# A change to a kernel

A Trainium2 kernel in raw Bass. Each change is traced through the code before it is run; then its result is given, and at the end why.

## The inputs

From the reference program:

~~~python
D_MODEL = 2048
BATCH = 1
SEQ = 256
DEPTH = 1
CHUNK = 64
Q_BLOCK = 128
FOX_HEADS = 8
FOX_HEAD_DIM = 128
DIFF_HEADS = 8
DIFF_QK_DIM = 64
DIFF_HEAD_DIM = 2 * DIFF_QK_DIM
ROPE_DIM = DIFF_QK_DIM // 4
ROPE_THETA = 500000.0
D_FF = 5504
CONV_WIDTH = 3
EPS = 1e-6
NEG_INF = -1e30
FOX_W = FOX_HEADS * FOX_HEAD_DIM
DIFF_W = DIFF_HEADS * DIFF_HEAD_DIM
MIX_W = FOX_W + DIFF_W
IN_COLS = 3 * FOX_W + FOX_HEADS + 3 * DIFF_W
kernel_name = "hybrid_fox_diffattn_convffn"
_drawn_inputs = setup_inputs
def setup_inputs(seed: int = 0) -> dict:
    key = jax.random.key(seed)
    ks = jax.random.split(key, 20)
    f32 = jnp.float32
    nrm = lambda k, shape, s: jax.random.normal(k, shape, f32) * s
    gain = lambda k, shape: 1.0 + 0.02 * jax.random.normal(k, shape, f32)
    return {
        "x": jax.random.normal(ks[0], (BATCH, SEQ, D_MODEL), f32),
        "norm1_g": gain(ks[1], (DEPTH, D_MODEL)),
        "w_in": nrm(ks[2], (DEPTH, D_MODEL, IN_COLS), D_MODEL ** -0.5),
        "b_forget": 3.0 + 0.5 * jax.random.normal(ks[3], (DEPTH, FOX_HEADS), f32),
        "fox_q_g": gain(ks[4], (DEPTH, FOX_HEAD_DIM)),
        "fox_k_g": gain(ks[5], (DEPTH, FOX_HEAD_DIM)),
        "diff_q_g": gain(ks[6], (DEPTH, DIFF_QK_DIM)),
        "diff_k_g": gain(ks[7], (DEPTH, DIFF_QK_DIM)),
        "lam_q1": nrm(ks[8], (DEPTH, DIFF_QK_DIM), 0.1),
        "lam_k1": nrm(ks[9], (DEPTH, DIFF_QK_DIM), 0.1),
        "lam_q2": nrm(ks[10], (DEPTH, DIFF_QK_DIM), 0.1),
        "lam_k2": nrm(ks[11], (DEPTH, DIFF_QK_DIM), 0.1),
        "diff_subln_g": gain(ks[12], (DEPTH, DIFF_HEAD_DIM)),
        "w_out": nrm(ks[13], (DEPTH, MIX_W, D_MODEL), MIX_W ** -0.5),
        "norm2_g": gain(ks[14], (DEPTH, D_MODEL)),
        "w_up": nrm(ks[15], (DEPTH, D_MODEL, 2 * D_FF), D_MODEL ** -0.5),
        "conv_w": nrm(ks[16], (DEPTH, CONV_WIDTH, 2 * D_FF), CONV_WIDTH ** -0.5),
        "conv_b": nrm(ks[17], (DEPTH, 2 * D_FF), 0.02),
        "w_down": nrm(ks[18], (DEPTH, D_FF, D_MODEL), D_FF ** -0.5),
    }
def setup_inputs(seed=0):
    import zlib
    import numpy as np
    out = dict(_drawn_inputs(seed))
    spreads = {}
    factors = {'norm1_g': 2.754,
     'fox_q_g': 8.0,
     'fox_k_g': 8.0,
     'diff_q_g': 4.749,
     'diff_k_g': 5.14,
     'lam_k1': 8.0,
     'lam_q2': 8.0,
     'diff_subln_g': 5.8,
     'norm2_g': 4.179,
     'conv_b': 4.385}
    for name, (base, spread) in spreads.items():
        noise = np.random.default_rng([zlib.crc32(name.encode()), seed]).standard_normal(out[name].shape)
        drawn = base * np.exp(spread * noise) if base else spread * noise
        out[name] = __import__('jax').numpy.asarray(drawn.astype(out[name].dtype))
    for name, factor in factors.items():
        out[name] = (out[name] * factor).astype(out[name].dtype)
    return out
~~~

## The kernel

This version passes the check below. Parts that the changes do not touch are left out, as marked.

~~~python
from contextlib import ExitStack
import numpy as np
import concourse.bass as bass
from concourse import mybir
F32 = mybir.dt.float32
F32R = mybir.dt.float32r
ALU = mybir.AluOpType
ACT = mybir.ActivationFunctionType
AX_X = mybir.AxisListType.X
P = 128
S, D, F = 256, 2048, 5504
H = 8
HD = 128
HEADS = 2 * H
M = S // P
KT = D // P
FT = F // P
QKV = 3 * HD
CHUNK, ROPE_HALF, DQK = 64, 8, 64
EPS = 1e-6
NEG = -1e30
LAMBDA_INIT = 0.2
RING = 4
PW = 1024
W0 = 2 * (QKV + H)
W1 = 2 * QKV
WARM_UP = 11
XW = 2 * S
IN_PIECES = 8 * HEADS
OUT_PIECES, UP_PIECES, DOWN_PIECES = KT * KT // 8, 2 * FT * KT // 8, FT * KT // 8
OUT0 = IN_PIECES
UP0 = OUT0 + OUT_PIECES
DOWN0 = UP0 + UP_PIECES
ALL_PIECES = DOWN0 + DOWN_PIECES
OCTET = 8
SROW = P + S
TW = 8 * 4 * ROPE_HALF
C_TRIG, C_ID, C_DM, C_FM, C_END = np.cumsum([0, 8 * ROPE_HALF, P, SROW, SROW]).tolist()
C_EARLY = C_DM + P
R_DG, R_BF, R_LAM, R_FG, R_END = np.cumsum([0, 8 * 2 * ROPE_HALF // 2, M * H, 4 * DQK, 2 * HD]).tolist()
V_G1, V_G2, V_SG, V_DQ, V_DK, V_CW, V_END = np.cumsum([0, KT, KT, 1, 1, 1, 8 * FT]).tolist()
B_T, B_S, B_O = 4, 5, 7
OUT_BANKS = [0, 1, 6, 3] + [4, 5, 0, 1] * 3
PAIR = [(h, b) for b in range(3) for h in (0, 1)] + [(0, 3)] + [(h, c - h) for c in range(4, 8) for h in (0, 1)] + [(1, 7)]
X_BEFORE = (2, 4, 5, 6, 8, 10, 12)
PAIR_END0 = PAIR.index((0, 7)) + 1
FOX_AT = dict(turn=2, scores=3, probs=5, values=6)
FOX1_AT = dict(turn=2, scores=3, probs=6, values=7)
DIFF_AT = dict(turn=2, scores=3, probs=6, values=7)
TRAIL_AT = dict(sums=1, norm=2, turn=4, hi=5, lo=6)
FORGET_AT = dict(scale=0, logits=0, exp=1, log=2, turn=3)
OUT_AT = dict(turn=1, scores=2, probs=4, values=5)
def hybrid_layer_kernel(nc, xT_d, w0_d, win_d, wrest_d, const_d, row_d, vec_d, out_d):
    c_d = nc.dram_tensor("c_scratch", (H, S), F32, kind="Internal").ap()
    with ExitStack() as ctx:
        def sb(name, cols, dt=F32, parts=P, stack=ctx):
            return stack.enter_context(nc.sbuf_tensor(name, [parts, cols], dt))
        def sem(name):
            return ctx.enter_context(nc.semaphore(name))
        ps = ctx.enter_context(nc.psum_tensor("ps", [P, 8 * 512], F32))
        raw = sb("raw", RING * PW)
        w_hi = sb("w_hi", RING * PW, F32R)
        w_lo = sb("w_lo", RING * PW, F32R)
        xT = sb("xT", KT * S)
        xs = sb("xs", KT * 2 * S, F32R)
        vec = sb("vec", V_END)
        r2bc = sb("r2bc", S)
        sqt = sb("sqt", 2 * S)
        accx = sb("accx", S)
        ones_mean = sb("ones_mean", P)
        lo_t = sb("lo_t", 2 * S)
        s_t = sb("s_t", 2 * S)
        u_t = sb("u_t", 2 * (S + 2))
        y2_t = sb("y2_t", 2 * S)
        y1_t = sb("y1_t", 2 * S)
        silu_t = sb("silu_t", S)
        a_t = sb("a_t", S)
        xu = sb("xu", 2 * S)
        ms2 = y2_t[:, S:2 * S]
        with ExitStack() as att:
            def sa(name, cols, dt=F32, parts=P):
                return sb(name, cols, dt, parts, att)
            mixed = sa("mixed", KT * 2 * S, F32R)
            hbias = sa("hbias", SROW)
            const = sa("const", C_END)
            row = sa("row", R_END)
# ... lines 87 to 112 left out
            s_sb = sa("s_sb", 2 * SROW)
            pd = sa("pd", SROW)
            pT = sa("pT", SROW)
            osq = sa("osq", S)
            on = sa("on", S)
            qkT = sa("qkT", 512)
        a_s = sb("a_s", FT * 2 * S, F32R)
        x_landed = [sem(f"x_landed{c}") for c in range(8)]
        raw_landed = [sem(f"raw_landed{s}") for s in range(RING)]
        vec_landed, conv_landed, const_landed = sem("vec_landed"), sem("conv_landed"), sem("const_landed")
        row_landed = sem("row_landed")
        c_stored, cbc_landed, cq_landed = sem("c_stored"), sem("cbc_landed"), sem("cq_landed")
        ones_set, pad_set = sem("ones_set"), sem("pad_set")
# ... lines 126 to 134 left out
        hi_ready, split_done, piece_used = sem("hi_ready"), sem("split_done"), sem("piece_used")
# ... lines 136 to 148 left out
        head_bias, z_raw = sem("head_bias"), sem("z_raw")
        xu_done, x1_done, x1hi_done, x1sq_done = sem("xu_done"), sem("x1_done"), sem("x1hi_done"), sem("x1sq_done")
        x1sum_done, h2_ready, rms2_mm, r2_ready = sem("x1sum_done"), sem("h2_ready"), sem("rms2_mm"), sem("r2_ready")
        g_lo, g_sum, g_u, g_y2, g_y1, g_y, g_silu = [sem(f"g_{n}") for n in ("lo", "sum", "u", "y2", "y1", "y", "silu")]
        v_lo, v_sum, v_u, v_y2, v_y1, v_y = [sem(f"v_{n}") for n in ("lo", "sum", "u", "y2", "y1", "y")]
        a_done, a_hi, a_lo = sem("a_done"), sem("a_hi"), sem("a_lo")
        lo_summed, tile_summed = sem("lo_summed"), sem("tile_summed")
        ou_done, o_done, stored = sem("ou_done"), sem("o_done"), sem("stored")
        def bank(b, lo=0, n=512):
            return ps[:, b * 512 + lo:b * 512 + lo + n]
        def f32(ap):
            return ap.bitcast(F32)
        def slot(t, s, n=PW, at=0):
            return t[:, s * PW + at:s * PW + at + n]
        def tile(t, i, n=S, width=S, at=0):
            return t[:, bass.ds(i * width + at, n)]
        def weave(ap):
            return ap.rearrange("p (k q) -> p q k", k=2)
        def part(t, h):
            return t.rearrange("p (k h j) -> p h k j", k=2, h=2)[:, h]
        def by_half(ap):
            return ap.rearrange("p (k j) -> p k j", k=2)
        def by_parity(ap):
            return ap.rearrange("p (j k) -> p k j", k=2)
        ident = const[:, C_ID:C_ID + P]
        block = ctx.enter_context(nc.Block())
        @block.sync
        def _(sp):
            def load_x(b):
                sp.dma_start(xT[:, b * XW:(b + 1) * XW], xT_d[:, b * XW:(b + 1) * XW]).then_inc(x_landed[b], 16)
            half = W0 // 2
            sp.dma_start(vec[:, 0:V_CW], vec_d[:, 0:V_CW]).then_inc(vec_landed, 16)
            load_x(0)
            sp.dma_start(raw[:, 0:half], w0_d[0][:, 0:half]).then_inc(w_first, 16)
            sp.dma_start(raw[:, half:W0], w0_d[0][:, half:W0]).then_inc(raw_landed[0], 16)
            for g, (h, b) in enumerate(PAIR):
                if g in X_BEFORE:
                    load_x(X_BEFORE.index(g) + 1)
                if g >= RING:
                    sp.wait_ge(split_done, g - RING + 1)
                if g and h == 0:
                    sp.dma_start(slot(raw, g % RING, W0), w0_d[b]).then_inc(raw_landed[g % RING], 16)
                if h == 1:
                    sp.dma_start(slot(raw, g % RING, W1), win_d[b * P:(b + 1) * P, :]).then_inc(raw_landed[g % RING], 16)
                if g == 9:
                    sp.dma_start(row[:, 0:R_FG], row_d[0:1, 0:R_FG].partition_broadcast(P)).then_inc(row_landed, 16)
            def in_pieces(i):
                for b in range(RING):
                    sp.wait_ge(split_done, i * RING + (b - RING + 1))
                    sp.dma_start(slot(raw, b, W1), win_d[bass.ds(i * (RING * P) + (b - 8) * P, P), :]
                                 ).then_inc(raw_landed[b], 16)
            sp.dma_start(const[:, 0:C_EARLY], const_d[:, 0:C_EARLY]).then_inc(const_landed, 16)
            with sp.Fori(4, 15) as i:
                in_pieces(i)
            sp.wait_ge(c_ready, 1)
            sp.dma_start(c_d, cT[:]).then_inc(c_stored, 16)
            sp.dma_start(row[:, R_FG:R_END], row_d[0:1, R_FG:R_END].partition_broadcast(P)).then_inc(fox_landed, 16)
            sp.dma_start(const[:, C_FM:C_FM + P], const_d[:, C_EARLY:C_EARLY + P]).then_inc(fox_landed, 16)
            in_pieces(15)
            in_pieces(16)
            sp.wait_ge(c_stored, 16)
            sp.dma_start(cbc[:], c_d.rearrange("h s -> (h s)").partition_broadcast(P)).then_inc(cbc_landed, 16)
            sp.dma_start(cq[:], c_d.rearrange("h (m p) -> p (h m)", p=P), allow_slow_non_contiguous=True
                         ).then_inc(cq_landed, 16)
            with sp.Fori(17, IN_PIECES // RING) as i:
                in_pieces(i)
            sp.dma_start(vec[:, V_CW:V_END], vec_d[:, V_CW:V_END]).then_inc(conv_landed, 16)
            with sp.Fori(IN_PIECES // RING, ALL_PIECES // RING) as i:
                for b in range(RING):
                    sp.wait_ge(split_done, i * RING + (b - RING + 1))
                    sp.dma_start(slot(raw, b), wrest_d[bass.ds(i * (RING * P) + (b - IN_PIECES) * P, P), :]
                                 ).then_inc(raw_landed[b], 16)
            for g in range(ALL_PIECES // RING * RING, ALL_PIECES):
                sp.wait_ge(split_done, g - RING + 1)
                sp.dma_start(slot(raw, g % RING), wrest_d[(g - IN_PIECES) * P:(g - IN_PIECES + 1) * P, :]
                             ).then_inc(raw_landed[g % RING], 16)
            for n in range(KT):
                sp.wait_ge(o_done, n + 1)
                sp.dma_start(out_d[n * P:(n + 1) * P, :], tile(xT, n)).then_inc(stored, 16)
            sp.wait_ge(stored, 16 * KT)
        @block.tensor
        def _(pe):
            def mm3_tokens(p, W, kt, s, k2):
                wh, wl = weave(slot(w_hi, s, W, k2 * W)), weave(slot(w_lo, s, W, k2 * W))
                for m in range(M):
                    o = bank(2 * p + m, 0, W)
                    xh = xs[:, kt * 2 * S + m * P:kt * 2 * S + (m + 1) * P]
                    xl = xs[:, kt * 2 * S + S + m * P:kt * 2 * S + S + (m + 1) * P]
                    pe.matmul(o, xh, wh, start=(kt == 0), stop=False, skip_group_check=True)
                    pe.matmul(o, xh, wl, start=False, stop=False, skip_group_check=True)
                    last = pe.matmul(o, xl, wh, start=False, stop=(kt == KT - 1), skip_group_check=True)
                return last
            def mm3_features(b, s, t, acts, start, stop):
                pe.matmul(bank(b), slot(w_hi, s, P, t * P), weave(acts), start=start, stop=False, skip_group_check=True)
                return pe.matmul(bank(b, S, S), slot(w_lo, s, P, t * P), part(acts, 0).rearrange("p k j -> p j k"),
                                 start=False, stop=stop, skip_group_check=True)
            def transposes(f, p, kind):
                pe.wait_ge(normed if kind == "fox" else rope_done, f)
                for i in range(2 * M):
                    qk, m = i // M, i % M
                    c = (p * M + m) * 2 * HD + qk * HD
                    last = pe.transpose(bank(B_T, i * P, P), qn[:, c:c + HD], ident)
                last.then_inc(tp_done, 1)
# ... lines 252 to 260 left out
            def prob_transposes(f, kind):
                pe.wait_ge(p_ready, f)
                src = s_sb if kind == "fox" else pd
                for i in range(3):
                    last = pe.transpose(bank(B_T, i * P, P), src[:, i * P:(i + 1) * P], ident)
                last.then_inc(pt_done, 1)
# ... lines 267 to 280 left out
            def out_transposes(f):
                pe.wait_ge(onorm_done, f)
                for m in range(M):
                    last = pe.transpose(bank(B_O, S + m * P, P), on[:, m * P:(m + 1) * P], ident)
                last.then_inc(oturn_done, 1)
            def forget_turn():
                pe.wait_ge(nlf_ready, 1)
                for m in range(M):
                    last = pe.transpose(ps[0:H, B_T * 512 + m * P:B_T * 512 + (m + 1) * P],
                                        z[:, 5 * M * H + m * H:5 * M * H + (m + 1) * H], ident)
                last.then_inc(c_turned, 1)
            def attention_steps(f, p, kind, b, at):
                if b == at["turn"]:
                    transposes(f, p, kind)
                if b == at["scores"]:
                    scores(f, kind)
                if b == at.get("probs"):
                    prob_transposes(f, kind)
                if b == at.get("values"):
                    values(f, p, kind)
            def projection(f, par, b):
                pe.wait_ge(split_done, f * 8 + (b + 1))
                if b == 0:
                    pe.wait_ge(evac_done, f * 4 - 4)
                for k2 in range(2):
                    last = mm3_tokens(par, QKV, 2 * b + k2, b % RING, k2)
                last.then_inc(piece_used, 1)
# ... lines 308 to 392 left out
            for n in range(4, KT):
                if n >= 6:
                    pe.wait_ge(x1_done, n - 5 if n < 8 else n - 3)
                for b in range(2):
                    g = 8 + 2 * (n - 4) + b
                    pe.wait_ge(split_done, OUT0 + g + 1)
                    for t in range(8):
                        kt = 8 * b + t
                        mxt = mixed[:, kt * 2 * S:(kt + 1) * 2 * S]
                        last = mm3_features(OUT_BANKS[n], g % RING, t, mxt, kt == 0, kt == KT - 1)
                    last.then_inc(piece_used, 1)
            def up_pair(i, first):
                for b in range(4):
                    pe.wait_ge(split_done, i * 4 + (UP0 + b + 1))
                    if b % 2 == 0 and not first:
                        pe.wait_ge(v_sum if b else g_sum, i)
                    for t in range(8):
                        kt = 8 * (b % 2) + t
                        if first and b < 2:
                            pe.wait_ge(h2_ready, kt + 1)
                        hs = xs[:, kt * 2 * S:(kt + 1) * 2 * S]
                        last = mm3_features(6 + b // 2, b, t, hs, kt == 0, kt == KT - 1)
                    last.then_inc(piece_used, 1)
                    if first and b == 1:
                        pe.wait_ge(x1sum_done, KT)
                        pe.matmul(bank(0, 0, S), ones_mean[:], accx[:, 0:S], start=True, stop=True,
                                  skip_group_check=True).then_inc(rms2_mm, 1)
            up_pair(0, True)
            with pe.Fori(1, FT) as i:
                up_pair(i, False)
            def down_piece(d, kt, s, edge=None):
                pe.wait_ge(split_done, d + (DOWN0 + 1))
                if edge == "start0":
                    pe.wait_ge(a_lo, FT - 2)
                    pe.wait_ge(r2_ready, 1)
                for n in range(OCTET):
                    if edge == "start0" and n == 6:
                        pe.wait_ge(g_sum, FT)
                        pe.wait_ge(v_sum, FT)
                    if edge == "start1":
                        pe.wait_ge(o_done, n + 1)
                    last = mm3_features(n, s, n, tile(a_s, kt, 2 * S, 2 * S),
                                        edge in ("start0", "start1"), False)
                    if edge == "lo" and n < OCTET - 1:
                        last.then_inc(lo_summed, 1)
                last.then_inc(piece_used, 1)
            def last_two(d, s, o):
                pe.wait_ge(split_done, DOWN0 + d + 2)
                for n in range(OCTET):
                    pe.wait_ge(ou_done, OCTET * o + n + 1)
                    for k in range(2):
                        kt = FT - 2 + k
                        a = a_s[:, kt * 2 * S:(kt + 1) * 2 * S]
                        ah, al = [part(a, h).rearrange("p k j -> p j k") for h in range(2)]
                        wh, wl = slot(w_hi, s + k, P, n * P), slot(w_lo, s + k, P, n * P)
                        pe.matmul(bank(n, 0, S), wh, ah, start=False, stop=False, skip_group_check=True)
                        pe.matmul(bank(n, 0, S), wh, al, start=False, stop=False, skip_group_check=True)
                        last = pe.matmul(bank(n, 0, S), wl, ah, start=False, stop=(k == 1), skip_group_check=True)
                    if n < OCTET - 1:
                        last.then_inc(tile_summed, 1)
                last.then_inc(piece_used, 2)
            for d in range(4):
                down_piece(d, d, d, "start0" if d == 0 else None)
            with pe.Fori(1, 10) as j:
                for b in range(4):
                    down_piece(j * 4 + b, j * 4 + b, b)
            down_piece(40, 40, 0, "lo")
            pe.wait_ge(a_lo, FT)
            last_two(41, 1, 0)
            down_piece(43, 0, 3, "start1")
            with pe.Fori(11, 20) as j:
                for b in range(4):
                    down_piece(j * 4 + b, j * 4 + (b - FT), b)
            for d in range(80, 84):
                down_piece(d, d - FT, d % RING, "lo" if d == 83 else None)
            last_two(84, 0, 1)
        @block.scalar
        def _(act):
            def split_hi(G, s, round_, w=PW, free=True):
                act.wait_ge(raw_landed[s], round_ * 16)
                if free:
                    act.wait_ge(piece_used, G - (RING - 1))
                act.activation(slot(w_hi, s, w), slot(raw, s, w), ACT.Copy).then_inc(hi_ready, 1)
            def x_hi(kt):
                if kt % 2 == 0:
                    act.wait_ge(x_landed[kt // 2], 16)
                act.activation(xs[:, kt * 2 * S:kt * 2 * S + S], xT[:, kt * S:(kt + 1) * S], ACT.Copy,
                               scale=vec[:, V_G1 + kt:V_G1 + kt + 1]).then_inc(xhi_ready, 1)
            def x_squares(b):
                for k in range(2):
                    if b:
                        act.wait_ge(xacc_done, 2 * b + k - 1)
                    act.activation(sqt[:, k * S:(k + 1) * S], xT[:, (2 * b + k) * S:(2 * b + k + 1) * S],
                                   ACT.Square).then_inc(xsq_done, 1)
            def evacuate(used, par, slot_, scale=True):
                act.wait_ge(piece_used, used)
                scales = [r1[:, m:m + 1] if scale else 1.0 for m in range(M)]
                for m in range(M):
# ... lines 491 to 495 left out
            def guess_rsqrt(y, x, x_ready, ln_done, guess, count):
                act.wait_ge(x_ready, count)
                act.activation(y, x, ACT.Ln).then_inc(ln_done, 1)
                act.wait_ge(ln_done, count)
                act.activation(y, y, ACT.Exp, scale=-0.5).then_inc(guess, 1)
            def copy_qkT(f, kind):
                act.wait_ge(tp_done, f)
                if kind == "fox":
                    act.activation(qkT[:], bank(B_T), ACT.Copy).then_inc(qkT_ready, 1)
                    return
                act.activation(qkT[:, 0:S], bank(B_T, 0, S), ACT.Copy, scale=qsc[:])
                act.activation(qkT[:, S:2 * S], bank(B_T, S, S), ACT.Copy).then_inc(qkT_ready, 1)
# ... lines 508 to 532 left out
            def out_sums(f):
                act.wait_ge(pv_done, f)
                for m in range(M):
                    last = act.activation(osq[:, m * P:(m + 1) * P], bank(B_O, m * P, P), ACT.Square,
                                          accum_out=oss[:, m:m + 1])
                last.then_inc(osq_done, 1)
            def out_guess(f):
                guess_rsqrt(org[:], oms[:], ors_in, ors_ln, ors_guess, f)
# ... lines 541 to 549 left out
            def trailing_steps(f, b):
                if b == TRAIL_AT["sums"]:
                    out_sums(f - 1)
                if b == TRAIL_AT["norm"]:
                    out_guess(f - 1)
                if b == TRAIL_AT["hi"]:
                    mix_hi(f - 1, "diff")
# ... lines 557 to 567 left out
            def head_norm(f, kind):
                n = 4 if kind == "fox" else 8
                guess_rsqrt(rsg[:, 0:n], ss2[:, 0:n], rstd_in, rstd_ln, rstd_guess, f)
            def split_next(f, b, w=W1):
                split_hi(f * 8 + (b + 4), b % RING, f * 2 + (2 + b // 4), w)
# ... lines 573 to 586 left out
            def first_pair(g):
                h, b = PAIR[g]
                if h == 0:
                    for kt in (2 * b, 2 * b + 1):
                        x_hi(kt)
                split_hi(g, g % RING, 1 + g // RING, W1 if h else W0, free=g >= RING)
# ... lines 593 to 668 left out
            def x1_parts(n, par, first=False):
                if not first:
                    act.wait_ge(x1sum_done, n - 1)
                act.wait_ge(x1_done, n + 1)
                act.activation(part(tile(xs, n, 2 * S, 2 * S), 0), by_parity(tile(xT, n)), ACT.Copy,
                               scale=tile(vec, n, 1, 1, V_G2)).then_inc(x1hi_done, 1)
                act.activation(sqt[:, par * S:(par + 1) * S], tile(xT, n), ACT.Square).then_inc(x1sq_done, 1)
# ... lines 676 to 678 left out
            def out_split(g):
                split_hi(OUT0 + g, g % RING, OUT0 // RING + 1 + g // RING)
# ... lines 681 to 694 left out
            def conv_tap2(i, gate):
                u, y2, off = (0, 0, 0) if gate else (S + 2, S, 4)
                act.wait_ge(g_u if gate else v_u, i + 1)
                act.activation(y2_t[:, y2:y2 + S], u_t[:, u + 2:u + 2 + S], ACT.Identity,
                               scale=tile(vec, i, 1, 8, V_CW + off + 2), bias=tile(vec, i, 1, 8, V_CW + off + 3)
                               ).then_inc(g_y2 if gate else v_y2, 1)
            def copy_lo(i, b, gate, first):
                if not first:
                    act.wait_ge(g_sum if gate else v_sum, i)
                lo = 0 if gate else S
                act.activation(lo_t[:, lo:lo + S], bank(6 + (not gate), S, S), ACT.Copy).then_inc(g_lo if gate else v_lo, 1)
            def act_hi(i):
                act.wait_ge(a_done, i + 1)
                act.activation(part(tile(a_s, i, 2 * S, 2 * S), 0), by_half(a_t[:]), ACT.Copy).then_inc(a_hi, 1)
# ... lines 709 to 733 left out
            for s in range(4):
                split_hi(DOWN0 + s + 4, s, DOWN0 // RING + 2)
                if s == 0:
                    conv_tap2(FT - 1, False)
                if s == 1:
                    act_hi(FT - 1)
            with act.Fori(1, 20) as j:
                for b in range(4):
                    split_hi(j * 4 + (DOWN0 + b + 4), b, j + (DOWN0 // RING + 2))
            for s in (80, 81):
                split_hi(DOWN0 + s + 4, s % RING, (DOWN0 + s + 4) // RING + 1)
        @block.vector
        def _(dve):
            def split_lo(G, s, w=PW):
                dve.wait_ge(hi_ready, G + 1)
                dve.tensor_tensor(slot(w_lo, s, w), slot(raw, s, w), f32(slot(w_hi, s, w)),
                                  ALU.subtract).then_inc(split_done, 1)
            def x_lo(kt):
                dve.wait_ge(xhi_ready, kt + 1)
                c = kt * 2 * S
                dve.scalar_tensor_tensor(out=xs[:, c + S:c + 2 * S], in0=xT[:, kt * S:(kt + 1) * S],
                                         scalar=vec[:, V_G1 + kt:V_G1 + kt + 1], in1=f32(xs[:, c:c + S]),
                                         op0=ALU.mult, op1=ALU.subtract).then_inc(xs_ready, 1)
            def newton(out, x, y, t, guess, count, sq_done, half_done, done):
                dve.wait_ge(guess, count)
                dve.tensor_tensor(t, y, y, ALU.mult).then_inc(sq_done, 1)
                dve.wait_ge(sq_done, count)
                dve.scalar_tensor_tensor(out=t, in0=x, scalar=-0.5, in1=t, op0=ALU.mult, op1=ALU.mult).then_inc(half_done, 1)
                dve.wait_ge(half_done, count)
                dve.scalar_tensor_tensor(out=out, in0=t, scalar=1.5, in1=y, op0=ALU.add, op1=ALU.mult).then_inc(done, 1)
            def head_squares(f, kind):
                n = 4 if kind == "fox" else 8
                dve.wait_ge(evac_done, f * 4 - 2)
                dve.tensor_reduce(ss[:, 0:n], sq[:].rearrange("p (n w) -> p n w", w=2 * M * HD // n), AX_X,
                                  ALU.add).then_inc(sumsq_done, 1)
# ... lines 769 to 847 left out
            def out_stats(f):
                dve.wait_ge(osq_done, f)
                dve.scalar_tensor_tensor(out=oms[:], in0=oss[:], scalar=1.0 / HD, in1=tile(le, f % 2, M, M), op0=ALU.mult,
                                         op1=ALU.add).then_inc(ors_in, 1)
            def norm_o(f):
                newton(ors[:], oms[:], org[:], onm[:], ors_guess, f, ors_sq, ors_half, ors_done)
                dve.wait_ge(ors_done, f)
                for m in range(M):
                    last = dve.tensor_scalar(on[:, m * P:(m + 1) * P], bank(B_O, m * P, P), ors[:, m:m + 1], None, ALU.mult)
                last.then_inc(onorm_done, 1)
# ... lines 858 to 878 left out
            def z_part(i):
                return z[:, i * M * H:(i + 1) * M * H]
            def before_split(f, kind, b, at, trail=False):
                if b == at["scores"]:
                    row_maxima(f, kind)
                if b == at["scores"] + 1:
                    normalise(f, kind)
                if trail and b == TRAIL_AT["lo"]:
                    mix_lo(f - 1, "diff")
# ... lines 888 to 908 left out
            def mean_square_x():
                dve.wait_ge(xmean_mm, 1)
                dve.tensor_scalar(rms_in[:], bank(B_S + 1, 0, M), EPS, None, ALU.add).then_inc(r1_in, 1)
                dve.wait_ge(r1_in, 1)
                dve.tensor_scalar(eps_q[:], rms_in[:], DQK * EPS, None, ALU.mult).then_inc(eps_ready, 1)
            def rms_x():
                newton(r1[:], rms_in[:], r1g[:], nt1[:], r1_guess, 1, r1_sq, r1_half, r1_ready)
            def lam():
                dve.wait_ge(lam_exp, 1)
                dve.tensor_tensor(lams[:, 0:1], lams[:, 3:4], lams[:, 2:3], ALU.subtract).then_inc(par_step, 1)
                dve.wait_ge(par_step, 1)
                dve.tensor_scalar(lams[:, 1:2], lams[:, 0:1], -LAMBDA_INIT, None, ALU.add).then_inc(lam_ready, 1)
# ... lines 921 to 928 left out
            def forget_log():
                dve.wait_ge(z_ln, 1)
                dve.tensor_tensor(z_part(5), z_part(4), z_part(0), ALU.subtract).then_inc(nlf_ready, 1)
            def forget_sums():
                dve.wait_ge(c_turned, 1)
                dve.tensor_tensor_scan(cT[:], ones_row[:], ps[0:H, B_T * 512:B_T * 512 + S], 0.0, ALU.mult,
                                       ALU.add).then_inc(c_ready, 1)
            def split_next(f, b, w=W1):
                split_lo(f * 8 + (b + 4), b % RING, w)
            def forget_steps(b):
                if b == FORGET_AT["logits"]:
                    forget_logits()
                if b == FORGET_AT["turn"]:
                    forget_sums()
# ... lines 943 to 1038 left out
            def x1_tile(n, b, par):
                u = by_half(xu[:, par * S:(par + 1) * S])
                dve.tensor_tensor(u, by_parity(bank(b, S, S)), by_half(tile(xT, n)), ALU.add).then_inc(xu_done, 1)
                dve.wait_ge(xu_done, n + 1)
                dve.tensor_tensor(by_half(tile(xT, n)), by_parity(bank(b, 0, S)), u, ALU.add).then_inc(x1_done, 1)
            def x1_lo(n):
                dve.wait_ge(x1hi_done, n + 1)
                xst = tile(xs, n, 2 * S, 2 * S)
                dve.scalar_tensor_tensor(out=part(xst, 1), in0=by_parity(tile(xT, n)), scalar=tile(vec, n, 1, 1, V_G2),
                                         in1=part(f32(xst), 0), op0=ALU.mult,
                                         op1=ALU.subtract).then_inc(h2_ready, 1)
# ... lines 1050 to 1054 left out
            def out_split(g):
                split_lo(OUT0 + g, g % RING)
            def out_tile(n):
                if n >= 4:
                    dve.wait_ge(piece_used, OUT0 + 2 * n + 2)
                x1_tile(n, OUT_BANKS[n], n % 2)
# ... lines 1061 to 1097 left out
            def gate_times_value(i):
                dve.wait_ge(v_y, i + 1)
                dve.wait_ge(g_silu, i + 1)
                dve.tensor_tensor(a_t[:], silu_t[:], y1_t[:, S:2 * S], ALU.mult).then_inc(a_done, 1)
            def act_lo(i):
                dve.wait_ge(a_hi, i + 1)
                ast = tile(a_s, i, 2 * S, 2 * S)
                dve.tensor_tensor(part(ast, 1), by_half(a_t[:]), part(f32(ast), 0), ALU.subtract).then_inc(a_lo, 1)
            def up_frame(i, first):
                for b in range(4):
# ... lines 1108 to 1113 left out
                    if b == 1:
                        if first:
                            dve.wait_ge(rms2_mm, 1)
                            dve.tensor_scalar(ms2[:], bank(0, 0, S), EPS, None, ALU.add).then_inc(r2_in, 1)
                            newton(r2bc[:], ms2[:], sqt[:, 0:S], sqt[:, S:2 * S], r2_guess, 1, r2_sq, r2_half, r2_ready)
                        sum_halves(i, True, first)
# ... lines 1120 to 1128 left out
                split_lo(DOWN0 + s + 4, s)
                if s == 0:
                    conv_taps(FT - 1, False)
                    gate_times_value(FT - 1)
                if s == 1:
                    act_lo(FT - 1)
            def add_lows(o):
                for n in range(OCTET):
                    t = OCTET * o + n
                    if n < OCTET - 1:
                        dve.wait_ge(lo_summed, (OCTET - 1) * o + n + 1)
                    else:
                        dve.wait_ge(piece_used, DOWN0 + FT * (o + 1) - 2)
                    x = by_half(xT[:, t * S:(t + 1) * S])
                    dve.tensor_tensor(x, by_parity(bank(n, S, S)), x, ALU.add).then_inc(ou_done, 1)
            def add_highs(o):
                for n in range(OCTET):
                    t = OCTET * o + n
                    if n < OCTET - 1:
                        dve.wait_ge(tile_summed, (OCTET - 1) * o + n + 1)
                    else:
                        dve.wait_ge(piece_used, DOWN0 + FT * (o + 1))
                    x = by_half(xT[:, t * S:(t + 1) * S])
                    dve.tensor_tensor(x, by_parity(bank(n, 0, S)), x, ALU.add).then_inc(o_done, 1)
            with dve.Fori(1, 9) as j:
                for b in range(4):
                    split_lo(j * 4 + (DOWN0 + b + 4), b)
            for s in (40, 41, 42):
                split_lo(DOWN0 + s, s % RING)
            add_lows(0)
            for s in (43, 44):
                split_lo(DOWN0 + s, s % RING)
            add_highs(0)
            for s in (45, 46, 47):
                split_lo(DOWN0 + s, s % RING)
            with dve.Fori(11, 20) as j:
                for b in range(4):
                    split_lo(j * 4 + (DOWN0 + b + 4), b)
            for s in (80, 81):
                split_lo(DOWN0 + s + 4, s % RING)
            add_lows(1)
            add_highs(1)
        @block.gpsimd
        def _(pool):
            def gain_tables():
                for m in range(M):
                    at = m * TW // M
                    table = trig[:, at:at + TW // M].rearrange("p (n a d) -> p n a d", n=4, a=2)
                    angles = const[:, C_TRIG + m * 4 * ROPE_HALF:C_TRIG + (m + 1) * 4 * ROPE_HALF]
                    angles = angles.rearrange("p (a d) -> p a d", a=2).unsqueeze(1).to_broadcast([P, 4, 2, 2 * ROPE_HALF])
                    gains = row[:, R_DG:R_BF].rearrange("p (n d) -> p n d", n=4)
                    last = pool.tensor_tensor(table, angles, gains.unsqueeze(2).to_broadcast([P, 4, 2, 2 * ROPE_HALF]),
                                              ALU.mult)
                last.then_inc(trig_ready, 1)
            def rotate(f, p):
# ... lines 1184 to 1190 left out
                pool.tensor_tensor(q4.rearrange("p n (a d) -> p n a d", a=2), prod[:, :, :, 0:ROPE_HALF],
                                   prod[:, :, :, ROPE_HALF:2 * ROPE_HALF], ALU.add).then_inc(rope_done, 1)
            pool.memset(const[:, C_DM + P:C_DM + 2 * P], 0.0)
            pool.memset(const[:, C_FM + P:C_FM + 2 * P], 0.0)
# ... lines 1195 to 1227 left out
            def scale_up(i, gate, first):
                off, u = (0, 2) if gate else (S, S + 4)
                pool.wait_ge(g_sum if gate else v_sum, i + 1)
                if not first:
                    pool.wait_ge(g_y if gate else v_y, i)
                pool.tensor_tensor(u_t[:, u:u + S], s_t[:, off:off + S], r2bc[:], ALU.mult).then_inc(g_u if gate else v_u, 1)
# ... lines 1234 to 1238 left out
def lay_out(x, norm1_g, w_in, b_forget, fox_q_g, fox_k_g, diff_q_g, diff_k_g, lam_q1, lam_k1, lam_q2, lam_k2,
            diff_subln_g, w_out, norm2_g, w_up, conv_w, conv_b, w_down):
    f = np.ascontiguousarray
    rows = lambda a: a[0].reshape(KT, P, -1)
    w = np.asarray(w_in)[0]
    fw = H * HD
    cut = [w[:, i * fw:(i + 1) * fw] for i in range(3)] + [w[:, 3 * fw + H + i * fw:3 * fw + H + (i + 1) * fw] for i in range(3)]
    flog = w[:, 3 * fw:3 * fw + H]
    def head(j):
        q, k, v = cut[3:6] if j < H else cut[0:3]
        c = slice((j % H) * HD, (j % H + 1) * HD)
        cols = [q[:, c], k[:, c], v[:, c]] + ([flog] if j == 0 else [])
        a = np.concatenate(cols, axis=1)
        a = np.concatenate([a[:, 0::2], a[:, 1::2]], axis=1)
        return a.reshape(8, 2, P, -1).transpose(0, 2, 1, 3).reshape(8, P, -1)
    win = np.concatenate([head(j) for j in range(1, HEADS)]).reshape(-1, W1)
    wo = np.asarray(w_out)[0].reshape(KT, P, KT, P)
    wo = np.concatenate([wo[H:], wo[:H]])
    out0 = wo[:, :, 0:4].reshape(8, 2, P, 4, P).transpose(0, 2, 1, 3, 4).reshape(8 * P, PW)
    out1 = wo[:, :, 4:].reshape(2, 8, P, KT - 4, P).transpose(3, 0, 2, 1, 4).reshape(-1, PW)
    wu = np.asarray(w_up)[0].reshape(2, 8, P, 2, FT, P)
    up = wu.transpose(4, 3, 0, 2, 1, 5).reshape(-1, PW)
    wd = np.asarray(w_down)[0].reshape(FT, P, 2, PW)
    down = wd.transpose(2, 0, 1, 3).reshape(-1, PW)
    i = np.arange(P)
    causal = np.where(i[None, :] <= i[:, None], 0.0, NEG).astype(np.float32)
    chunk = np.where(i[None, :] // CHUNK <= i[:, None] // CHUNK, 0.0, NEG).astype(np.float32)
    inv = (np.float32(500000.0) ** (-np.arange(0, 16, 2, dtype=np.float32) / np.float32(16))).astype(np.float32)
    ang = np.arange(S, dtype=np.float32)[:, None] * inv[None, :]
    cos, sin = np.cos(ang).astype(np.float32), np.sin(ang).astype(np.float32)
    trig = np.concatenate([cos, -sin, sin, cos], axis=1).reshape(M, P, -1).transpose(1, 0, 2).reshape(P, -1)
    const = np.concatenate([trig, np.eye(P, dtype=np.float32), chunk, causal], axis=1)
    dq, dk = diff_q_g[0], diff_k_g[0]
    turn = 2 * ROPE_HALF
    row = np.concatenate([dq[:turn], dq[:turn], dk[:turn], dk[:turn], b_forget[0], b_forget[0],
                          lam_q1[0], lam_k1[0], lam_q2[0], lam_k2[0], fox_q_g[0], fox_k_g[0]])[None]
    def turned(g, fill):
        return np.tile(np.concatenate([np.full(2 * ROPE_HALF, fill, np.float32), g[2 * ROPE_HALF:]]), 2)[:, None]
    cw = np.concatenate([np.asarray(conv_w)[0], np.asarray(conv_b)], axis=0)
    cw = cw.reshape(4, 2, FT, P).transpose(3, 2, 1, 0).reshape(P, -1)
    vec = np.concatenate([norm1_g[0].reshape(KT, P).T, norm2_g[0].reshape(KT, P).T, diff_subln_g[0][:, None],
                          turned(dq, 1.0), turned(dk, DQK ** -0.5), cw], axis=1)
    xT = np.asarray(x)[0].T.reshape(KT, P, S).transpose(1, 0, 2).reshape(P, -1)
    return dict(xT=f(xT), w0=f(head(0)), win=f(win), wrest=f(np.concatenate([out0, out1, up, down])), const=f(const),
                row=f(row), vec=f(vec))
def kernel(**inputs):
    import concourse.bacc as bacc
    from concourse.bass_utils import run_bass_kernel_spmd
    arrays = lay_out(**{k: np.asarray(v) for k, v in inputs.items()})
    nc = bacc.Bacc("TRN2", target_bir_lowering=False, num_devices=1)
    args = [nc.dram_tensor("in_" + n, a.shape, F32, kind="ExternalInput").ap() for n, a in arrays.items()]
    out = nc.dram_tensor("out", (D, S), F32, kind="ExternalOutput").ap()
    hybrid_layer_kernel(nc, *args, out)
    got = run_bass_kernel_spmd(nc, [{"in_" + n: a for n, a in arrays.items()}], core_ids=[0]).results[0]["out"]
    return np.ascontiguousarray(got.T).reshape(1, S, D)
~~~

## The check

Each version is built for the chip and then run in the instruction-level simulator with its race detector on. The run must end, and the outputs must be finite and agree with the reference within bounds. A version can fail by a data race, a semaphore race, a deadlock, NaN or inf, wrong values, a read of memory that it has not written, or a refusal by the build. The simulator fills memory that was never written with NaN and refuses most reads of bytes that still belong to an earlier tile.

## Change 1, to the kernel above

~~~diff
--- before.py
+++ after.py
@@ -32,7 +32,8 @@
 UP0 = OUT0 + OUT_PIECES
 DOWN0 = UP0 + UP_PIECES
 ALL_PIECES = DOWN0 + DOWN_PIECES
-OCTET = 8
+BLOCK = 512
+LAST = [(0, 0, 2), (1, 0, 2), (0, 1, 2), (1, 1, 0), (1, 1, 1)]
 SROW = P + S
 TW = 8 * 4 * ROPE_HALF
 C_TRIG, C_ID, C_DM, C_FM, C_END = np.cumsum([0, 8 * ROPE_HALF, P, SROW, SROW]).tolist()
@@ -62,7 +63,6 @@
         w_hi = sb("w_hi", RING * PW, F32R)
         w_lo = sb("w_lo", RING * PW, F32R)
         xT = sb("xT", KT * S)
-        xs = sb("xs", KT * 2 * S, F32R)
         vec = sb("vec", V_END)
         r2bc = sb("r2bc", S)
         sqt = sb("sqt", 2 * S)
@@ -77,6 +77,8 @@
         a_t = sb("a_t", S)
         xu = sb("xu", 2 * S)
         ms2 = y2_t[:, S:2 * S]
+        up_in, hidden = ExitStack(), ExitStack()
+        xs = sb("xs", KT * 2 * S, F32R, stack=up_in)
         with ExitStack() as att:
             def sa(name, cols, dt=F32, parts=P):
                 return sb(name, cols, dt, parts, att)
@@ -116,7 +118,10 @@
             osq = sa("osq", S)
             on = sa("on", S)
             qkT = sa("qkT", 512)
-        a_s = sb("a_s", FT * 2 * S, F32R)
+        a_s = sb("a_s", FT * 2 * S, F32R, stack=hidden)
+        hidden.close()
+        up_in.close()
+        x1_t, x1_tok = sb("x1_t", KT * S), sb("x1_tok", M * D)
         x_landed = [sem(f"x_landed{c}") for c in range(8)]
         raw_landed = [sem(f"raw_landed{s}") for s in range(RING)]
         vec_landed, conv_landed, const_landed = sem("vec_landed"), sem("conv_landed"), sem("const_landed")
@@ -152,8 +157,8 @@
         g_lo, g_sum, g_u, g_y2, g_y1, g_y, g_silu = [sem(f"g_{n}") for n in ("lo", "sum", "u", "y2", "y1", "y", "silu")]
         v_lo, v_sum, v_u, v_y2, v_y1, v_y = [sem(f"v_{n}") for n in ("lo", "sum", "u", "y2", "y1", "y")]
         a_done, a_hi, a_lo = sem("a_done"), sem("a_hi"), sem("a_lo")
-        lo_summed, tile_summed = sem("lo_summed"), sem("tile_summed")
-        ou_done, o_done, stored = sem("ou_done"), sem("o_done"), sem("stored")
+        x1_turned, x1_moved, tile_summed = sem("x1_turned"), sem("x1_moved"), sem("tile_summed")
+        o_done, stored = sem("o_done"), sem("stored")
         def bank(b, lo=0, n=512):
             return ps[:, b * 512 + lo:b * 512 + lo + n]
         def f32(ap):
@@ -170,6 +175,9 @@
             return ap.rearrange("p (k j) -> p k j", k=2)
         def by_parity(ap):
             return ap.rearrange("p (j k) -> p k j", k=2)
+        def out_block(o, m, blk, half=2):
+            n, at = (BLOCK, 0) if half == 2 else (BLOCK // 2, half * BLOCK // 2)
+            return bank(4 * o + 2 * m + blk, at, n), x1_tok[:, m * D + o * PW + blk * BLOCK + at:m * D + o * PW + blk * BLOCK + at + n]
         ident = const[:, C_ID:C_ID + P]
         block = ctx.enter_context(nc.Block())
         @block.sync
@@ -222,10 +230,13 @@
                 sp.wait_ge(split_done, g - RING + 1)
                 sp.dma_start(slot(raw, g % RING), wrest_d[(g - IN_PIECES) * P:(g - IN_PIECES + 1) * P, :]
                              ).then_inc(raw_landed[g % RING], 16)
-            for n in range(KT):
-                sp.wait_ge(o_done, n + 1)
-                sp.dma_start(out_d[n * P:(n + 1) * P, :], tile(xT, n)).then_inc(stored, 16)
-            sp.wait_ge(stored, 16 * KT)
+            for o in range(2):
+                for n, (m, blk, half) in enumerate(LAST):
+                    at, w = (0, BLOCK) if half == 2 else (half * BLOCK // 2, BLOCK // 2)
+                    c = o * PW + blk * BLOCK + at
+                    sp.wait_ge(o_done, len(LAST) * o + n + 1)
+                    sp.dma_start(out_d[m * P:(m + 1) * P, c:c + w], x1_tok[:, m * D + c:m * D + c + w]).then_inc(stored, 16)
+            sp.wait_ge(stored, 16 * 2 * len(LAST))
         @block.tensor
         def _(pe):
             def mm3_tokens(p, W, kt, s, k2):
@@ -420,52 +431,40 @@
             up_pair(0, True)
             with pe.Fori(1, FT) as i:
                 up_pair(i, False)
-            def down_piece(d, kt, s, edge=None):
+            def mm3_down(o, m, blk, kt, s, start, stop, half=2):
+                ah, al = [tile(a_s, kt, P, 2 * S, m * S + h * P) for h in range(2)]
+                wh, wl = [weave(slot(w, s, BLOCK, blk * BLOCK)) for w in (w_hi, w_lo)]
+                if half < 2:
+                    wh, wl = [w[:, half * P:(half + 1) * P] for w in (wh, wl)]
+                to, _ = out_block(o, m, blk, half)
+                pe.matmul(to, ah, wh, start=start, stop=False, skip_group_check=True)
+                pe.matmul(to, ah, wl, start=False, stop=False, skip_group_check=True)
+                return pe.matmul(to, al, wh, start=False, stop=stop, skip_group_check=True)
+            def down_piece(d, o, kt, s, start=False):
                 pe.wait_ge(split_done, d + (DOWN0 + 1))
-                if edge == "start0":
-                    pe.wait_ge(a_lo, FT - 2)
-                    pe.wait_ge(r2_ready, 1)
-                for n in range(OCTET):
-                    if edge == "start0" and n == 6:
-                        pe.wait_ge(g_sum, FT)
-                        pe.wait_ge(v_sum, FT)
-                    if edge == "start1":
-                        pe.wait_ge(o_done, n + 1)
-                    last = mm3_features(n, s, n, tile(a_s, kt, 2 * S, 2 * S),
-                                        edge in ("start0", "start1"), False)
-                    if edge == "lo" and n < OCTET - 1:
-                        last.then_inc(lo_summed, 1)
+                for blk in range(2):
+                    for m in range(M):
+                        last = mm3_down(o, m, blk, kt, s, start, False)
                 last.then_inc(piece_used, 1)
             def last_two(d, s, o):
                 pe.wait_ge(split_done, DOWN0 + d + 2)
-                for n in range(OCTET):
-                    pe.wait_ge(ou_done, OCTET * o + n + 1)
+                for n, (m, blk, half) in enumerate(LAST):
                     for k in range(2):
-                        kt = FT - 2 + k
-                        a = a_s[:, kt * 2 * S:(kt + 1) * 2 * S]
-                        ah, al = [part(a, h).rearrange("p k j -> p j k") for h in range(2)]
-                        wh, wl = slot(w_hi, s + k, P, n * P), slot(w_lo, s + k, P, n * P)
-                        pe.matmul(bank(n, 0, S), wh, ah, start=False, stop=False, skip_group_check=True)
-                        pe.matmul(bank(n, 0, S), wh, al, start=False, stop=False, skip_group_check=True)
-                        last = pe.matmul(bank(n, 0, S), wl, ah, start=False, stop=(k == 1), skip_group_check=True)
-                    if n < OCTET - 1:
+                        last = mm3_down(o, m, blk, FT - 2 + k, (s + k) % RING, False, k == 1, half)
+                    if n < len(LAST) - 1:
                         last.then_inc(tile_summed, 1)
                 last.then_inc(piece_used, 2)
-            for d in range(4):
-                down_piece(d, d, d, "start0" if d == 0 else None)
-            with pe.Fori(1, 10) as j:
-                for b in range(4):
-                    down_piece(j * 4 + b, j * 4 + b, b)
-            down_piece(40, 40, 0, "lo")
+            pe.wait_ge(r2_ready, 1)
+            pe.wait_ge(a_lo, FT - 2)
+            for d in range(FT - 2):
+                down_piece(d, 0, d, d % RING, d == 0)
             pe.wait_ge(a_lo, FT)
-            last_two(41, 1, 0)
-            down_piece(43, 0, 3, "start1")
-            with pe.Fori(11, 20) as j:
-                for b in range(4):
-                    down_piece(j * 4 + b, j * 4 + (b - FT), b)
-            for d in range(80, 84):
-                down_piece(d, d - FT, d % RING, "lo" if d == 83 else None)
-            last_two(84, 0, 1)
+            last_two(FT - 2, (FT - 2) % RING, 0)
+            pe.wait_ge(g_sum, FT)
+            pe.wait_ge(v_sum, FT)
+            for d in range(FT, 2 * FT - 2):
+                down_piece(d, 1, d - FT, d % RING, d == FT)
+            last_two(2 * FT - 2, (2 * FT - 2) % RING, 1)
         @block.scalar
         def _(act):
             def split_hi(G, s, round_, w=PW, free=True):
@@ -737,7 +736,18 @@
                     conv_tap2(FT - 1, False)
                 if s == 1:
                     act_hi(FT - 1)
-            with act.Fori(1, 20) as j:
+            def move_block(i, jj):
+                src = x1_t[32 * i:32 * (i + 1), :].rearrange("p (n m t) -> p m n t", n=KT, m=M)[:, :, :, 32 * jj:32 * (jj + 1)]
+                dst = x1_tok[32 * jj:32 * (jj + 1), :].rearrange("p (m n d) -> p m n d", n=KT, m=M)[:, :, :, 32 * i:32 * (i + 1)]
+                act.activation(dst, src, ACT.Copy).then_inc(x1_moved, 1)
+            with act.Fori(1, 4) as j:
+                for b in range(4):
+                    split_hi(j * 4 + (DOWN0 + b + 4), b, j + (DOWN0 // RING + 2))
+            act.wait_ge(x1_turned, KT)
+            for s in range(16, 32):
+                split_hi(DOWN0 + s + 4, s % RING, s // RING + (DOWN0 // RING + 2))
+                move_block(s // 4 - 4, s % 4)
+            with act.Fori(8, 20) as j:
                 for b in range(4):
                     split_hi(j * 4 + (DOWN0 + b + 4), b, j + (DOWN0 // RING + 2))
             for s in (80, 81):
@@ -1132,33 +1142,25 @@
                     gate_times_value(FT - 1)
                 if s == 1:
                     act_lo(FT - 1)
-            def add_lows(o):
-                for n in range(OCTET):
-                    t = OCTET * o + n
-                    if n < OCTET - 1:
-                        dve.wait_ge(lo_summed, (OCTET - 1) * o + n + 1)
-                    else:
-                        dve.wait_ge(piece_used, DOWN0 + FT * (o + 1) - 2)
-                    x = by_half(xT[:, t * S:(t + 1) * S])
-                    dve.tensor_tensor(x, by_parity(bank(n, S, S)), x, ALU.add).then_inc(ou_done, 1)
-            def add_highs(o):
-                for n in range(OCTET):
-                    t = OCTET * o + n
-                    if n < OCTET - 1:
-                        dve.wait_ge(tile_summed, (OCTET - 1) * o + n + 1)
+            def add_x1(o):
+                for n, (m, blk, half) in enumerate(LAST):
+                    if n < len(LAST) - 1:
+                        dve.wait_ge(tile_summed, (len(LAST) - 1) * o + n + 1)
                     else:
                         dve.wait_ge(piece_used, DOWN0 + FT * (o + 1))
-                    x = by_half(xT[:, t * S:(t + 1) * S])
-                    dve.tensor_tensor(x, by_parity(bank(n, 0, S)), x, ALU.add).then_inc(o_done, 1)
-            with dve.Fori(1, 9) as j:
+                    sums, x1 = out_block(o, m, blk, half)
+                    dve.tensor_tensor(x1, sums, x1, ALU.add).then_inc(o_done, 1)
+            dve.wait_ge(piece_used, DOWN0)
+            for s in range(4, 12):
+                split_lo(DOWN0 + s + 4, s % RING)
+                for n in (2 * (s - 4), 2 * (s - 4) + 1):
+                    dve.transpose(x1_t[:, n * S:(n + 1) * S], tile(xT, n)).then_inc(x1_turned, 1)
+            with dve.Fori(3, 10) as j:
                 for b in range(4):
                     split_lo(j * 4 + (DOWN0 + b + 4), b)
-            for s in (40, 41, 42):
-                split_lo(DOWN0 + s, s % RING)
-            add_lows(0)
-            for s in (43, 44):
-                split_lo(DOWN0 + s, s % RING)
-            add_highs(0)
+            split_lo(DOWN0 + 44, 0)
+            dve.wait_ge(x1_moved, 16)
+            add_x1(0)
             for s in (45, 46, 47):
                 split_lo(DOWN0 + s, s % RING)
             with dve.Fori(11, 20) as j:
@@ -1166,8 +1168,7 @@
                     split_lo(j * 4 + (DOWN0 + b + 4), b)
             for s in (80, 81):
                 split_lo(DOWN0 + s + 4, s % RING)
-            add_lows(1)
-            add_highs(1)
+            add_x1(1)
         @block.gpsimd
         def _(pool):
             def gain_tables():
@@ -1258,8 +1259,8 @@
     out1 = wo[:, :, 4:].reshape(2, 8, P, KT - 4, P).transpose(3, 0, 2, 1, 4).reshape(-1, PW)
     wu = np.asarray(w_up)[0].reshape(2, 8, P, 2, FT, P)
     up = wu.transpose(4, 3, 0, 2, 1, 5).reshape(-1, PW)
-    wd = np.asarray(w_down)[0].reshape(FT, P, 2, PW)
-    down = wd.transpose(2, 0, 1, 3).reshape(-1, PW)
+    wd = np.asarray(w_down)[0].reshape(FT, P, 2, 2, BLOCK // 2, 2)
+    down = wd.transpose(2, 0, 1, 3, 5, 4).reshape(-1, PW)
     i = np.arange(P)
     causal = np.where(i[None, :] <= i[:, None], 0.0, NEG).astype(np.float32)
     chunk = np.where(i[None, :] // CHUNK <= i[:, None] // CHUNK, 0.0, NEG).astype(np.float32)
@@ -1287,7 +1288,7 @@
     arrays = lay_out(**{k: np.asarray(v) for k, v in inputs.items()})
     nc = bacc.Bacc("TRN2", target_bir_lowering=False, num_devices=1)
     args = [nc.dram_tensor("in_" + n, a.shape, F32, kind="ExternalInput").ap() for n, a in arrays.items()]
-    out = nc.dram_tensor("out", (D, S), F32, kind="ExternalOutput").ap()
+    out = nc.dram_tensor("out", (S, D), F32, kind="ExternalOutput").ap()
     hybrid_layer_kernel(nc, *args, out)
     got = run_bass_kernel_spmd(nc, [{"in_" + n: a for n, a in arrays.items()}], core_ids=[0]).results[0]["out"]
-    return np.ascontiguousarray(got.T).reshape(1, S, D)
+    return got.reshape(1, S, D)
~~~

### Trace

1. Diff in order.
   - Constants: OCTET goes; BLOCK=512 and LAST (five entries per half) come.
   - SBUF: xs moves onto stack up_in, a_s onto stack hidden; both close at once, then x1_t (4096 columns) and x1_tok (4096 columns) are allocated in the freed space.
   - Semaphores: lo_summed and ou_done go; x1_turned and x1_moved come.
   - out_block maps (o,m,blk,half) to bank 4o+2m+blk and a column range of x1_tok.
   - sync: ten stores instead of sixteen.
   - tensor: the down product puts tokens on the partitions; banks 0-3 for o=0, 4-7 for o=1.
   - scalar: sixteen move_block copies. vector: sixteen 32x32-block transposes, add_x1.
   - Host: w_down columns permuted; output (S,D).

2. Addresses. Is the allocator a stack? `with ExitStack() as att` already frees the attention tensors before a_s. In the new order xs is entered, then att, att is freed, a_s is entered above xs, then hidden and up_in close in reverse order. x1_t and x1_tok start where xs started: xs is 16*512*4 = 32 KiB, x1_t 16 KiB, x1_tok 16 KiB (M*D = 4096 fp32). Together they cover exactly xs's 32 KiB and never reach a_s. xs previously stood before vec; the total before att is unchanged, so the peak is unchanged. xu and ms2 are unaffected.

3. Who still reads xs when x1_t is written? The last reader is up_pair(FT-1), ending with piece_used = DOWN0. The vector engine has `dve.wait_ge(piece_used, DOWN0)` before the first transpose, with IN 128, OUT 32, UP 86, so DOWN0 = 128+32+86 = 246? UP_PIECES = 2*43*16//8 = 172, so DOWN0 = 332, DOWN_PIECES = 86, ALL = 418. TensorE completes matmuls in order, and the count reaches 332 only when up_pair's last piece is done. xs writers (x1_parts, x1_lo) precede the h2_ready waits. x1_tok is written by the scalar engine after x1_turned reaches 16, itself after that wait. Closed.

4. Does the wait on piece_used>=332 jam the vector queue? Before it, split_lo up to DOWN0+7 ran (s=0..3 of the tail). PE needs pieces up to 331 split, and conv taps of FT-1, already issued earlier. up_pair(42) waits v_sum/g_sum at 42, from earlier frames. No cycle.

5. Values in x1_t. Tile n of xT is [128 features, 256 tokens]. The 32x32 block transpose gives x1_t[32i+r, n*256+32c+k] = xT[32i+k, n*256+32c+r]. Token 32c+r, with c = 4m+jj. move_block(i,jj): source partitions 32i.., columns n, m, t in 32jj..32jj+32; destination partitions 32jj.., columns m*2048+n*128+32i+k. Destination partition 32jj+r is token m*128+32jj+r, feature n*128+32i+k. Source r holds feature 32i+k, token m*128+32jj+r. They agree. The source view is `p (n m t) -> p m n t`, t=128; destination `p (m n d) -> p m n d`, d=128; both [32,2,16,32]. Calls: s=16..31 give i = 0..3, jj = 0..3, all sixteen pairs.

6. Are these operands legal? VectorE transpose fp32 SBUF to SBUF on 32x32 blocks of [128,256]: the Trainium skill states DVE transposes in independent 32x32 blocks; it lists no fp32 limit. ScalarE copies start at partitions 0/32/64/96 with input and output in different quadrants where i and jj differ; dim 0 steps one row, three free dims. The sources are ready: scalar waits x1_turned 16. The transposes read xT; last written by x1_tile on the same engine far earlier, and its o-phase additions no longer write xT. x1_done is waited on by other instructions; is the vector's own completion covered? The x1hi_done wait in x1_lo(n) follows the scalar's wait on x1_done n+1, so the write is complete.

7. add_x1(0): waits x1_moved 16, then tile_summed n+1 for n<4, and piece_used 332+43 = 375 for n=4. tile_summed gets four increments per half, so half 1 waits 4+n+1. last_two gives piece_used 2. It reads PSUM bank 4o+2m+blk as one input, x1_tok the other. Only one PSUM input. In place, identical ranges. o_done reaches 5, 10; sync waits 5o+n+1. The vector's own order suffices as increments on one engine.

8. PSUM. Half 0 starts in banks 0-3, previously used by rms2 bank 0 (r2_ready waited, a vector newton after the bank read), output projection banks 0, 1 and 3, and the input projection in bank 2. OUT_BANKS are 0,1,6,3,4,5,0,1...; their reads end before h2_ready 16 which up_pair(0) waited. Half 1 uses banks 4-7: 6 and 7 are the up banks, guarded by g_sum and v_sum FT. copy_lo reads precede sum_halves through g_lo; sum_halves is left out, but g_sum was the existing guard at n==6. Banks 4,5 were finished with x1. Half 0's readers of banks 0-3 do not meet half 1's writers. The last two blocks share bank (m=1,blk=1): `(1, 1, 0), (1, 1, 1)`, bank 3. After half 0's last matmul, tile_summed increments to 4, and the vector reads the left half of bank 3 while PE writes its right half. That is a TensorE write and a VectorE read on the same bank and quadrants, unordered.

9. Is that certain? n=3 is (1,1,0): three matmuls for k=0,1 into columns 0-255 of bank 3, then tile_summed++. PE goes straight to n=4, six matmuls into columns 256-511 of bank 3, with no wait. add_x1 n=3 waits only tile_summed>=4 and reads bank 3, columns 0-255. The Trainium skill says a read at disjoint columns of the same bank and quadrant still collides and must be guarded by bank. Could vector be late enough always? With n=0..2 adds of 512 fp32 PSUM columns each at roughly 0.65 µs, against PE blocks of six 512-column matmuls of about 1.3 µs, vector keeps up and waits on tile_summed; n=4's six matmuls of 256 columns take about 0.64 µs, beside the read of columns 0-255. Overlap follows. The old code: add_lows read bank n while PE worked on later banks; last_two waited ou_done before re-entering bank n. So the old version ordered bank by bank.

10. Does any wait close it? PE's n=4 carries split_done at entry only; no o_done wait survives (the old `edge == "start1"` and ou_done waits are removed). Nothing orders them. The same pattern occurs in half 1, bank 7.

11. Remaining places. Weights: wd columns regrouped (blk, parity, 256); weave gives `p q k`, 256x2, restoring feature order; halves take 128 q, 256 columns, matching at=half*256. Activation: a_s tile 512 wide at m*S+h*P. part() is `(k h j)`, k=m, h=hi/lo, so m*256+h*128 is right; by_half gives token m*128+j. tile with static ints through bass.ds was used likewise. First matmul start=True on (bank) clears the whole bank, one group per bank, fine; the half groups use start=False on set bits.

12. Vector split counts: DOWN0+8..15 from s=4..11, then j=3..9 gives 16..43, then 44, 45-47, 48..83, 84, 85. Scalar: 4..7, then j=1..3 8..19, s=16..31 20..35, j=8..19 36..83, 84, 85. Complete. Round for s=16: 4+85 = 89, as j=4 would give. Slots reused: last_two(41,1) needs 41,42 split; 44 needs piece 40 used. Vector reaches add_x1(0) after splitting 44; PE needs only 42 for last_two. No deadlock; scalar's move needs turned 16, which vector issues after hi through 15 (scalar has done through 19, needing piece_used 16 pieces behind: piece 15 used needs split 15). No cycle.

13. Ranking: deadlock, space and values close. The one open place is the final half-block split, where VectorE reads bank 3 columns 0-255 while TensorE writes columns 256-511 unordered. Whether the checker treats disjoint bytes in a bank as a conflict is the only doubt; a PSUM bank conflict counts as a data race in this check. Forecast: a data race at bank 3.

Verdict before the run: it fails with a data race (chance of passing: 27 in 100).

### Result

The version failed with a data race.

~~~text
PsumBankConflict: PSUM bank conflict (core 0): DVE READ(ps) and the earlier PE WRITE(ps) both use PSUM bank 3, partitions 0-31, and nothing orders them: the earlier instruction is PE instruction #5554 and engine DVE is only synchronized with PE instructions through #5548.
Prior Instruction I-3180 :  PE Matmult out=[dt.float32@ps_set+1792:[[4096, 128], [1, 256]]] in=[dt.float32r@w_hi_set+2688:[[4096, 128], [1, 128], [256, 2]], dt.float32r@a_s_set+21888:[[22016, 128], [1, 128]]] start_tensor_calc=False stop_tensor_calc=True tile_size=(128, 128) tile_position=(0, 0)  update:S[piece_used]+=2
Current Instruction I-6338 : DVE TensorTensor wait:S[tile_summed]>=4 out=[dt.float32@x1_tok_set+2560:[[4096, 128], [1, 256]]] in=[dt.float32@ps_set+1536:[[4096, 128], [1, 256]], dt.float32@x1_tok_set+2560:[[4096, 128], [1, 256]]] op=AluOpType.add  update:S[o_done]++1
~~~

## Trying a fix

Step 8 found it: PE #5554 is the `piece_used` matmul of entry `(1, 1, 1)`, beside the DVE read after `tile_summed` 4, synchronized only through #5548, in bank 3. Bank 7 repeats it. `last_two` must wait for the first half's add before the second half.

~~~diff
--- before.py
+++ after.py
@@ -450,4 +450,6 @@
                 pe.wait_ge(split_done, DOWN0 + d + 2)
                 for n, (m, blk, half) in enumerate(LAST):
+                    if half == 1:
+                        pe.wait_ge(o_done, len(LAST) * o + n)
                     for k in range(2):
                         last = mm3_down(o, m, blk, FT - 2 + k, (s + k) % RING, False, k == 1, half)
~~~

The waits are for `o_done` 4 and 9, reached when the add of `(1, 1, 0)` has read bank 3 or 7; the fifth add already waits on `piece_used`. No cycle appears: the vector engine's prior splits, through 44 and 85, need pieces used only through 40 and 81. The counts and space stay unchanged. Remaining doubt is a hidden fault in half 1 or wrong output values, although both layouts recount correctly. Chance of passing: 88 in 100.

The patched version passed the check.

The run confirms that waiting for the first part's add clears the conflict of bank 3 and leaves no other that the check sees; the patched version was not run on a chip. The same condition guards bank 7, though no run tested that wait alone. The patch cures the fault. It gives up the overlap of that add with the second part's matmuls and keeps the split, its two adds and its two stores.

## Why change 1 failed

The deciding rule, from the Trainium skill's PSUM page, is that two engines must be kept apart by bank and quadrant, not by address. Before the change each of the eight output tiles of a half had a bank of its own, and `add_highs` read a bank only after `last_two` had finished there. A run on a chip would go wrong if the two overlap: that page measured `PSUM_COLLISION` and wrong reads, disjoint columns included. Not run on a chip.

The trace in hindsight. The forecast of the trace was right. Step 8 found the shared bank, and steps 9 and 10 showed that no wait separates the two parts. The first result settles the doubt in step 13: the checker counts disjoint columns of one bank as a conflict. Step 10's bank 7 was not reached without a guard: the patched version has the wait there as well.

Two steps hold a false clause. Step 4 has TensorE need the conv taps of FT-1 to bring `piece_used` to 332; for that frame `up_pair` waits only for `split_done` and for `g_sum` and `v_sum` at 42. The other is in step 12: "needing piece_used 16 pieces behind". `split_hi` waits for `G - (RING - 1)`, so for down piece 19 it is DOWN0+16, meaning down pieces 0 to 15 used. The conclusion of no cycle stands in both steps.

Step 3's sum of 246 is replaced there by 332. Step 8 leaned on the left-out `sum_halves`, and step 2 on stack-like allocation.

To carry over. When a matmul output block is split so that one part is read while the next is computed, check that the parts lie in different PSUM banks or in different 32-partition quadrants of one bank, or that a wait keeps the reader and the writer apart; disjoint columns are not enough.
